# Vector-engine ordering of the per-block gate column in the expert loop

A Trainium2 kernel in raw Bass, reviewed for correctness before it was run.

## The reference

~~~python
import jax, jax.numpy as jnp
from jax import lax
import numpy as np
D_MODEL = 1024
BATCH = 1
SEQ = 2048
DEPTH = 1
CHUNK = 64
MIX_WIDTH = D_MODEL
HEAD_DIM = 64
SB_WIDTH = MIX_WIDTH // 2
SB_HEADS = SB_WIDTH // HEAD_DIM
RW_WIDTH = MIX_WIDTH - SB_WIDTH
RW_HEADS = RW_WIDTH // HEAD_DIM
DECAY_LORA = 32
AAA_LORA = 32
GATE_LORA = 96
Q_BLOCK = 128
SB_COLS = 3 * SB_WIDTH
RW_COLS = 3 * RW_WIDTH + DECAY_LORA + AAA_LORA + GATE_LORA
IN_COLS = SB_COLS + RW_COLS
N_GROUPS = 4
EXPERTS_PER_GROUP = 8
N_EXPERTS = N_GROUPS * EXPERTS_PER_GROUP
TOP_K = 2
D_EXPERT = 512
EXPERT_BLOCK = 128
NORM_EPS = 1e-6
LN_X_EPS = 64e-5
kernel_name = 'hybrid_stickbreak_rwkv7_hmoe_block'
def rms_norm(x, gain):
    xf = x.astype(jnp.float32)
    y = xf * lax.rsqrt(jnp.mean(xf * xf, axis=-1, keepdims=True) + NORM_EPS)
    return (y * gain.astype(jnp.float32)).astype(x.dtype)
def stick_breaking_attention(q, k, v):
    S, d = q.shape[2], q.shape[3]
    scale = d ** -0.5
    outs = []
    for blk in range(S // Q_BLOCK):
        t0 = blk * Q_BLOCK
        end = t0 + Q_BLOCK
        z = jnp.einsum('bhtd,bhsd->bhts', q[:, :, t0:end], k[:, :, :end]).astype(jnp.float32) * scale
        t_idx = t0 + jnp.arange(Q_BLOCK)[:, None]
        s_idx = jnp.arange(end)[None, :]
        causal = s_idx < t_idx
        log_keep = jnp.where(causal, jax.nn.log_sigmoid(-z), 0.0)
        suffix = lax.cumsum(log_keep, axis=3, reverse=True)
        after = jnp.concatenate([suffix[..., 1:], jnp.zeros_like(suffix[..., :1])], axis=-1)
        weights = jnp.where(causal, jnp.exp(jax.nn.log_sigmoid(z) + after), 0.0)
        outs.append(jnp.einsum('bhts,bhsd->bhtd', weights.astype(v.dtype), v[:, :, :end]))
    return jnp.concatenate(outs, axis=2)
def token_shift(p, mu):
    prev = jnp.pad(p, ((0, 0), (1, 0), (0, 0)))[:, :-1]
    return p + (prev - p) * mu
def rwkv7_time_mix(p, mu, w0, w_up, a0, a_up, g_up, k_k, k_a, r_k, ln_w, ln_b):
    B, S, _ = p.shape
    f32 = jnp.float32
    pf = token_shift(p.astype(f32), mu.astype(f32))
    c = RW_WIDTH
    r = pf[..., :c]
    k = pf[..., c:2 * c]
    v = pf[..., 2 * c:3 * c]
    wd = pf[..., 3 * c:3 * c + DECAY_LORA]
    ad = pf[..., 3 * c + DECAY_LORA:3 * c + DECAY_LORA + AAA_LORA]
    gd = pf[..., 3 * c + DECAY_LORA + AAA_LORA:]
    w = -jax.nn.softplus(-(w0.astype(f32) + jnp.tanh(wd) @ w_up.astype(f32))) - 0.5
    decay = jnp.exp(-jnp.exp(w))
    a = jax.nn.sigmoid(a0.astype(f32) + ad @ a_up.astype(f32))
    g = jax.nn.sigmoid(gd) @ g_up.astype(f32)
    heads = lambda t: t.reshape(B, S, RW_HEADS, HEAD_DIM)
    r, k, v, decay, a = heads(r), heads(k), heads(v), heads(decay), heads(a)
    kk = k * k_k.astype(f32).reshape(RW_HEADS, HEAD_DIM)
    kk = kk / jnp.maximum(jnp.sqrt(jnp.sum(kk * kk, axis=-1, keepdims=True)), 1e-12)
    k = k * (1.0 + (a - 1.0) * k_a.astype(f32).reshape(RW_HEADS, HEAD_DIM))
    xs = tuple(jnp.moveaxis(t, 1, 0) for t in (r, decay, k, v, -kk, kk * a))
    def step(state, inp):
        r_t, w_t, k_t, v_t, a_t, b_t = inp
        sa = jnp.einsum('bhvk,bhk->bhv', state, a_t)
        state = (state * w_t[:, :, None, :] + sa[..., None] * b_t[:, :, None, :]
                 + v_t[..., None] * k_t[:, :, None, :])
        return state, jnp.einsum('bhvk,bhk->bhv', state, r_t)
    state0 = jnp.zeros((B, RW_HEADS, HEAD_DIM, HEAD_DIM), f32)
    _, y = lax.scan(step, state0, xs)
    y = jnp.moveaxis(y, 0, 1)
    mean = jnp.mean(y, axis=-1, keepdims=True)
    var = jnp.mean(jnp.square(y - mean), axis=-1, keepdims=True)
    yn = ((y - mean) * lax.rsqrt(var + LN_X_EPS) * ln_w.astype(f32).reshape(RW_HEADS, HEAD_DIM)
          + ln_b.astype(f32).reshape(RW_HEADS, HEAD_DIM))
    bonus = jnp.sum(r * k * r_k.astype(f32), axis=-1, keepdims=True) * v
    out = (yn + bonus).reshape(B, S, c) * g
    return out.astype(p.dtype)
def hierarchical_moe(h, w_rg, w_re, w_g, w_u, w_d):
    B, S, D = h.shape
    hf = h.reshape(-1, D)
    n_tok = B * S
    group_logits = (hf @ w_rg).astype(jnp.float32)
    group_prob = jax.nn.softmax(group_logits, axis=-1)
    group_idx = jnp.argmax(group_logits, axis=-1).astype(jnp.int32)
    group_gate = jnp.take_along_axis(group_prob, group_idx[:, None], axis=-1)
    exp_logits = (hf @ w_re).astype(jnp.float32).reshape(n_tok, N_GROUPS, EXPERTS_PER_GROUP)
    in_group = jnp.take_along_axis(exp_logits, group_idx[:, None, None], axis=1)[:, 0]
    top_p, top_i = lax.top_k(jax.nn.softmax(in_group, axis=-1), TOP_K)
    gates = group_gate * top_p / jnp.sum(top_p, axis=-1, keepdims=True)
    eid = (group_idx[:, None] * EXPERTS_PER_GROUP + top_i.astype(jnp.int32)).reshape(-1)
    n_slot = n_tok * TOP_K
    order = jnp.argsort(eid).astype(jnp.int32)
    sorted_eid = eid[order]
    counts = jnp.zeros((N_EXPERTS,), jnp.int32).at[eid].add(1)
    padded = (counts + EXPERT_BLOCK - 1) // EXPERT_BLOCK * EXPERT_BLOCK
    pad_end = jnp.cumsum(padded).astype(jnp.int32)
    pad_start = pad_end - padded
    start = jnp.cumsum(counts).astype(jnp.int32) - counts
    dest_sorted = pad_start[sorted_eid] + jnp.arange(n_slot, dtype=jnp.int32) - start[sorted_eid]
    slot_dest = jnp.zeros((n_slot,), jnp.int32).at[order].set(dest_sorted)
    n_rows = (n_slot + EXPERT_BLOCK - 1) // EXPERT_BLOCK * EXPERT_BLOCK + N_EXPERTS * EXPERT_BLOCK
    n_blocks = n_rows // EXPERT_BLOCK
    token_of_slot = jnp.arange(n_slot, dtype=jnp.int32) // TOP_K
    buf = jnp.zeros((n_rows, D), h.dtype).at[slot_dest].set(hf[token_of_slot])
    block_start = jnp.arange(n_blocks, dtype=jnp.int32) * EXPERT_BLOCK
    block_eid = jnp.minimum(jnp.sum((pad_end[None, :] <= block_start[:, None]).astype(jnp.int32), axis=1),
                            N_EXPERTS - 1)
    def expert_block(args):
        xb, e = args
        return (jax.nn.silu(xb @ w_g[e]) * (xb @ w_u[e])) @ w_d[e]
    out = lax.map(expert_block, (buf.reshape(n_blocks, EXPERT_BLOCK, D), block_eid)).reshape(n_rows, D)
    y = jnp.sum(out[slot_dest].reshape(n_tok, TOP_K, D) * gates[..., None].astype(h.dtype), axis=1)
    return y.reshape(B, S, D)
def setup_inputs(seed: int = 0) -> dict:
    key = jax.random.key(seed)
    ks = jax.random.split(key, 24)
    L = DEPTH
    f32 = jnp.float32
    nrm = lambda k, shape: jax.random.normal(k, shape, f32)
    lin = lambda k, shape, fan_in: nrm(k, shape) * fan_in ** -0.5
    return {
        'x': nrm(ks[0], (BATCH, SEQ, D_MODEL)),
        'norm1_gain': 1.0 + 0.1 * nrm(ks[1], (L, D_MODEL)),
        'w_in': lin(ks[2], (L, D_MODEL, IN_COLS), D_MODEL),
        'sb_q_gain': 1.0 + 0.1 * nrm(ks[3], (L, HEAD_DIM)),
        'sb_k_gain': 1.0 + 0.1 * nrm(ks[4], (L, HEAD_DIM)),
        'rw_shift_mu': jax.random.uniform(ks[5], (L, RW_COLS), f32),
        'rw_w0': jax.random.uniform(ks[6], (L, RW_WIDTH), f32, minval=-6.5, maxval=-1.5),
        'rw_w_up': 0.1 * lin(ks[7], (L, DECAY_LORA, RW_WIDTH), DECAY_LORA),
        'rw_a0': 0.1 * nrm(ks[8], (L, RW_WIDTH)),
        'rw_a_up': lin(ks[9], (L, AAA_LORA, RW_WIDTH), AAA_LORA),
        'rw_g_up': lin(ks[10], (L, GATE_LORA, RW_WIDTH), GATE_LORA),
        'rw_k_k': 0.85 + 0.05 * nrm(ks[11], (L, RW_WIDTH)),
        'rw_k_a': 1.0 + 0.05 * nrm(ks[12], (L, RW_WIDTH)),
        'rw_r_k': 0.1 * nrm(ks[13], (L, RW_HEADS, HEAD_DIM)),
        'rw_ln_w': 1.0 + 0.1 * nrm(ks[14], (L, RW_WIDTH)),
        'rw_ln_b': 0.02 * nrm(ks[15], (L, RW_WIDTH)),
        'w_out': lin(ks[16], (L, MIX_WIDTH, D_MODEL), MIX_WIDTH),
        'norm2_gain': 1.0 + 0.1 * nrm(ks[17], (L, D_MODEL)),
        'w_router_group': lin(ks[18], (L, D_MODEL, N_GROUPS), D_MODEL),
        'w_router_expert': lin(ks[19], (L, D_MODEL, N_EXPERTS), D_MODEL),
        'w_exp_gate': lin(ks[20], (L, N_EXPERTS, D_MODEL, D_EXPERT), D_MODEL),
        'w_exp_up': lin(ks[21], (L, N_EXPERTS, D_MODEL, D_EXPERT), D_MODEL),
        'w_exp_down': lin(ks[22], (L, N_EXPERTS, D_EXPERT, D_MODEL), D_EXPERT),
    }
def reference(x, norm1_gain, w_in, sb_q_gain, sb_k_gain, rw_shift_mu, rw_w0, rw_w_up, rw_a0,
              rw_a_up, rw_g_up, rw_k_k, rw_k_a, rw_r_k, rw_ln_w, rw_ln_b, w_out, norm2_gain,
              w_router_group, w_router_expert, w_exp_gate, w_exp_up, w_exp_down):
    B, S, _ = x.shape
    for l in range(DEPTH):
        h = rms_norm(x, norm1_gain[l])
        proj = h @ w_in[l]
        sb = proj[..., :SB_COLS]
        q = rms_norm(sb[..., :SB_WIDTH].reshape(B, S, SB_HEADS, HEAD_DIM), sb_q_gain[l]).transpose(0, 2, 1, 3)
        k = rms_norm(sb[..., SB_WIDTH:2 * SB_WIDTH].reshape(B, S, SB_HEADS, HEAD_DIM), sb_k_gain[l]).transpose(0, 2, 1, 3)
        v = sb[..., 2 * SB_WIDTH:].reshape(B, S, SB_HEADS, HEAD_DIM).transpose(0, 2, 1, 3)
        sb_out = stick_breaking_attention(q, k, v).transpose(0, 2, 1, 3).reshape(B, S, SB_WIDTH)
        rw_out = rwkv7_time_mix(proj[..., SB_COLS:], rw_shift_mu[l], rw_w0[l], rw_w_up[l], rw_a0[l],
                                rw_a_up[l], rw_g_up[l], rw_k_k[l], rw_k_a[l], rw_r_k[l],
                                rw_ln_w[l], rw_ln_b[l])
        mix = jnp.concatenate([sb_out, rw_out], axis=-1)
        x = x + mix @ w_out[l]
        h2 = rms_norm(x, norm2_gain[l])
        x = x + hierarchical_moe(h2, w_router_group[l], w_router_expert[l],
                                 w_exp_gate[l], w_exp_up[l], w_exp_down[l])
    return x
_drawn_inputs = setup_inputs
def setup_inputs(seed=0):
    import zlib
    import numpy as np
    out = dict(_drawn_inputs(seed))
    spreads = {}
    factors = {'rw_w_up': 7.651, 'rw_ln_b': 3.108}
    for name, (base, spread) in spreads.items():
        noise = np.random.default_rng([zlib.crc32(name.encode()), seed]).standard_normal(out[name].shape)
        drawn = base * np.exp(spread * noise) if base else spread * noise
        out[name] = __import__('jax').numpy.asarray(drawn.astype(out[name].dtype))
    for name, factor in factors.items():
        out[name] = (out[name] * factor).astype(out[name].dtype)
    return out
~~~

## The kernel before

This version failed with a data race:

~~~text
RaceCondition: Single-core race (core 0)
READ(gate70) without proper synchronization with prior op WRITE(gate70) which is DVE instruction #1685, but this READ is only synchronized with DVE instructions through #1684.
Prior Instruction I-22630 : DVE TensorCopy out=[dt.float32@gate70_set:[[1, 128], [1, 1]]] in=[dt.float32@gate_all_set:[[196, 128], [1, 1]]] 
Current Instruction I-22636 : DVE TensorScalarPtr wait:S[p7_silu_ready]>=1 out=[dt.float32@h7_set:[[128, 128], [1, 128]]] in=[dt.float32@sil_set:[[128, 128], [1, 128]], dt.float32@gate70_set:[[1, 128], [1, 1]], dt.float32@up_ps7_set:[[512, 128], [1, 128]]] op0=AluOpType.mult reverse0=False op1=AluOpType.mult reverse1=False apply_transpose=False is_tensor_scalar_addr=False is_scalar_tensor_tensor=True is_tensor_tensor_scan=False negate_second_output=False  update:S[p7_h_ready]++1
~~~

Parts that the change does not touch are left out, as marked.

~~~python
from contextlib import ExitStack
import concourse.bass as bass
from concourse import mybir
F32 = mybir.dt.float32
I32 = mybir.dt.int32
U32 = mybir.dt.uint32
ALU = mybir.AluOpType
ACT = mybir.ActivationFunctionType
AX_X = mybir.AxisListType.X
P = 128
SEQ, D = 2048, 1024
NT = SEQ // P
KT = D // P
HD = 64
SBW = D // 2
SB_COLS = 3 * SBW
LW, LA, LG = 32, 32, 96
RW_COLS = 3 * SBW + LW + LA + LG
IN_COLS = SB_COLS + RW_COLS
PAIRS = SBW // P
N_GROUPS, PER_GROUP = 4, 8
NE = N_GROUPS * PER_GROUP
FF = 512
ROWS = 32
MAX_BLOCKS = 2 * SEQ // ROWS + 2 * NE
SLOTS = 3
TABLE = MAX_BLOCKS + 4
NORM_EPS, LN_X_EPS = 1e-6, 64e-5
EXP_HALF = 0.6065306597126334
class Program:
    def __init__(self, nc, stack):
        self.nc, self.stack = nc, stack
        self.gates_passed = [stack.enter_context(nc.semaphore("gates_passed"))] * 2
CREDIT = 16
# ... lines 35 to 40 left out
def makers(nc, ctx, program):
    def sb(name, shape, dt=F32):
        return ctx.enter_context(nc.sbuf_tensor(name, shape, dt))
    def pb(name, shape):
        return ctx.enter_context(nc.psum_tensor(name, shape, F32))
    def sem(name):
        return program.stack.enter_context(nc.semaphore(name))
# ... lines 48 to 289 left out
def project_channels(nc, ctx, program, front, w_in, rw_shift_mu, pT_dram, rec, load_first_pair):
    sb, pb, sem = makers(nc, ctx, program)
    h_all = front.h_all
    NFULL = RW_COLS // P
    REST = RW_COLS - NFULL * P
    LOOPED = NFULL // 2 * 2
    GT = 512
    NG = SEQ // GT
# ... lines 298 to 311 left out
    NCH = NFULL + 1
# ... lines 313 to 427 left out
class Sticks:
    CH = 512
# ... lines 430 to 449 left out
def stick_breaking(nc, ctx, program, front, qT_dram, kT_dram, v_dram, mixT_dram, rec, rec_inputs, mix):
    sb, pb, sem = makers(nc, ctx, program)
    plan = Sticks()
    CH = plan.CH
    steps, N, EACH, GROUPS = plan.steps, plan.N, plan.each, plan.groups
    KEPT = 3
    SCALE = HD ** -0.5
# ... lines 457 to 476 left out
    NCH, NG = RW_COLS // P + 1, SEQ // 512
# ... lines 478 to 642 left out
class Recurrence:
    C, GT = HD, 256
    NG, NC = SEQ // GT, GT // HD
    LEVELS = (2, 4, 8, 16, 32)
    NL = len(LEVELS)
    LORA = 3 * SBW
    STEPS = PAIRS // 2 * NG
    HS = [slice(0, HD), slice(HD, P)]
    W0, A0, KK, KA, NOT_KA, RK, LNW, LNB = range(8)
    N_WEIGHTS = 10 * 16
    def __init__(self, nc, ctx, program, pT_dram):
        sb, _, sem = makers(nc, ctx, program)
        C, GT, NL = self.C, self.GT, self.NL
# ... lines 656 to 697 left out
    def make_masks(self, pool):
        C = self.C
# ... lines 700 to 739 left out
def time_mixing(nc, program, rec, mixT_dram, mix, ps):
    with ExitStack() as ctx:
        sb, pb, sem = makers(nc, ctx, program)
        C, GT, NG, NC, NL, STEPS, HS = rec.C, rec.GT, rec.NG, rec.NC, rec.NL, rec.STEPS, rec.HS
        LORA, N_WEIGHTS = rec.LORA, rec.N_WEIGHTS
# ... lines 745 to 757 left out
        AR = sb("AR", [P, 3, 2, NC, 2, C])
# ... lines 759 to 762 left out
        XX = sb("XX", [P, 2, 2, 2, NC, C])
        ATl = sb("ATl", [P, NL, NC, C])
        T1 = sb("T1", [P, 2, NC, C])
        U, SA = sb("U", [P, 2, C]), sb("SA", [P, 2, C])
        S = sb("S_state", [P, 2, 2, C])
# ... lines 768 to 770 left out
        X, Y, Z, R = [ps[:, 2 * x:2 * x + 2, :] for x in range(4)]
# ... lines 772 to 798 left out
        with nc.Block() as block:
# ... lines 800 to 1131 left out
            def _(pe):
                TILES = [(st, HS[h], HS[h] if st == 0 else HS[1 - h]) for h in range(2) for st in range(2)]
# ... lines 1134 to 1246 left out
                FIRST, SECOND = [t for t in TILES if t[0] == 0], [t for t in TILES if t[0] == 1]
# ... lines 1248 to 1436 left out
class MixOut:
    def __init__(self, program, high, ps, w_out, mixT_dram):
        sem = lambda name: program.stack.enter_context(program.nc.semaphore(name))
# ... lines 1440 to 1459 left out
def mix_out_and_route(nc, program, E_all, ranks, gates, totals, x, norm2_gain, w_rg, w_re, experts, mix, ps, x1_dram, h2_dram):
    with ExitStack() as ctx:
        sb, pb, sem = makers(nc, ctx, program)
        NL = N_GROUPS + NE
# ... lines 1464 to 1486 left out
        E = sb("E", [P, 2, 2, NE])
# ... lines 1488 to 1691 left out
def place_slots(nc, program, E_all, ranks, totals, gates, n_blocks, first_block, n_pairs, from_all, to_all, gate_all):
    with ExitStack() as ctx:
        sb, pb, sem = makers(nc, ctx, program)
        QUARTERS = [slice(q * ROWS, (q + 1) * ROWS) for q in range(4)]
        LO, UP = QUARTERS[0], QUARTERS[1]
        SHIFT = ROWS.bit_length() - 1
# ... lines 1698 to 1719 left out
        PARTS = 4
        EACH = 2 * NT // PARTS
# ... lines 1722 to 1790 left out
                dve.drain()
                for part in range(PARTS):
                    cs = slice(part * EACH, (part + 1) * EACH)
                    dve.tensor_tensor(in_row[:, cs, :], count[:, 0:ROWS].unsqueeze(1).to_broadcast([P, EACH, ROWS]),
                                      part_f[:, cs].unsqueeze(2).to_broadcast([P, EACH, ROWS]), ALU.is_equal).then_inc(rows_ready, 1)
                    dve.tensor_tensor(in_block[:, cs, :], count[:, :].unsqueeze(1).to_broadcast([P, EACH, TABLE]),
                                      block_f[:, cs].unsqueeze(2).to_broadcast([P, EACH, TABLE]), ALU.is_equal)
                    dve.drain()
                    dve.tensor_tensor(row_token[:, cs, :], in_row[:, cs, :],
                                      token[:, cs].unsqueeze(2).to_broadcast([P, EACH, ROWS]), ALU.mult).then_inc(rows_ready, 1)
                dve.tensor_copy(total_i[:, :], ends[:, NE - 1:NE])
                dve.tensor_copy(n_blocks[:, 0:NE - 1], blocks[:, 0:NE - 1])
                dve.tensor_copy(first_block[:, :], starts[:, :])
                dve.tensor_scalar(quarter[:, :], quarter[:, :], SHIFT, None, ALU.arith_shift_right)
                dve.drain()
                dve.tensor_scalar(n_pairs[:, 0:1], total_i[:, :], 1, None, ALU.add)
                dve.tensor_scalar(n_pairs[:, 1:2], total_i[:, :], 1, None, ALU.subtract)
                dve.drain()
                dve.tensor_scalar(n_pairs[:, :], n_pairs[:, :], 1, None, ALU.arith_shift_right)
                dve.drain()
                dve.tensor_copy(even[:, :], n_pairs[:, 0:1])
                dve.drain()
                dve.tensor_scalar(even[:, :], even[:, :], 2.0, None, ALU.mult)
                dve.drain()
                dve.tensor_tensor(even[:, :], even[:, :], starts[:, NE - 1:NE], ALU.subtract)
                dve.drain()
                dve.tensor_copy(n_blocks[:, NE - 1:NE], even[:, :])
                dve.wait_ge(tabled, 1)
                dve.scalar_tensor_tensor(empty[:, :], token_ps[LO, 0:TABLE], 0.0, spare[:, :], ALU.is_equal, ALU.mult)
                dve.tensor_copy(gate_f[UP, :], gate_ps[UP, 0:TABLE])
                dve.drain()
                dve.scalar_tensor_tensor(to_f[:, :], token_ps[LO, 0:TABLE], -1.0, empty[:, :], ALU.add, ALU.add).then_inc(to_ready, 1)
                dve.wait_ge(spread_done, 1)
                dve.tensor_copy(to_row[:, :], to_ps[:, 0:TABLE])
                dve.tensor_copy(gate_all[:, :], all_ps[:, 0:TABLE])
                dve.drain()
                dve.tensor_scalar(from_all[:, :], to_row[:, :], SEQ - 1, None, ALU.min)
                dve.tensor_scalar(to_all[:, :], to_row[:, :], 2, None, ALU.arith_shift_left)
                dve.drain()
                dve.tensor_scalar(from_all[:, :], from_all[:, :], 2, None, ALU.arith_shift_left)
                dve.tensor_tensor(to_all[:, :], to_all[:, :], quarter[:, :], ALU.add)
                dve.drain()
                dve.tensor_tensor(from_all[:, :], from_all[:, :], quarter[:, :], ALU.add)
                dve.drain()
def run_experts(nc, program, n_blocks, first_block, n_pairs, from_all, to_all, gate_all, experts, h2_dram, out):
    with ExitStack() as ctx:
        sb, pb, sem = makers(nc, ctx, program)
        FT = FF // P
        QUARTERS = [slice(q * ROWS, (q + 1) * ROWS) for q in range(4)]
        wg, wu, wd = experts.wg, experts.wu, experts.wd
        gu_loaded, d_loaded = experts.gu_loaded, experts.d_loaded
        take = [sb(f"take7{j}", [P, 1], I32) for j in range(2)]
        put = [sb(f"put7{j}", [P, 1], I32) for j in range(2)]
        gate = [sb(f"gate7{j}", [P, 1]) for j in range(2)]
        xg = [sb(f"xg{j}", [P, D // 4]) for j in range(2)]
        xT = sb("xT", [P, KT * ROWS])
        sil = sb("sil", [P, P])
        h = sb("h7", [P, P])
        hT = sb("hT7", [P, FT * ROWS])
        y = [sb(f"y7{j}", [P, D // 4]) for j in range(2)]
        warm = sb("warm7", [P, 1])
        gate_ps, up_ps, y_ps = [pb(n, [P, 512]) for n in ("gate_ps7", "up_ps7", "y_ps7")]
        names = "rows_known h_ready gate_done up_done silu_ready hT_ready y_done y_copied".split()
        rows_known, h_ready, gate_done, up_done, silu_ready, hT_ready, y_done, y_copied = [sem(f"p7_{n}") for n in names]
        gathered = [sem(f"p7_gathered{j}") for j in range(2)]
        stored = [sem(f"p7_stored{j}") for j in range(2)]
        on_pe, on_pool = program.gates_passed
        h2_quarters = h2_dram.rearrange("t (q d) -> (t q) d", q=4)
        out_quarters = out.rearrange("t (q d) -> (t q) d", q=4)
        def start_of(eng, e):
            return eng.value_load(first_block[0:1, bass.ds(e, 1)], min_val=0, max_val=MAX_BLOCKS - 2)
        def count_of(eng, e):
            return eng.value_load(n_blocks[0:1, bass.ds(e, 1)], min_val=2, max_val=SEQ // ROWS + 1)
        def pairs_of(eng):
            return eng.value_load(n_pairs[0:1, 0:1], min_val=NE, max_val=MAX_BLOCKS // 2)
        def last_pair(eng):
            return eng.value_load(n_pairs[0:1, 1:2], min_val=NE - 1, max_val=MAX_BLOCKS // 2 - 1)
        def pairs_of_blocks(eng, pairs, one_block):
            for b in range(4):
                one_block(b, b % 2, b // 2, first=(b == 0))
            with eng.Fori(2, pairs) as i:
                for j in range(2):
                    one_block(i * 2 + j, j, i, first=False)
        give_credit(nc, y_copied)
        with nc.Block() as block:
            @block.sync
            def _(sp):
                def refill(e, s):
                    sp.wait_ge(y_done, start_of(sp, e + 1))
                    experts.load(sp, e + SLOTS, s)
                experts.load(sp, SLOTS - 1, SLOTS - 1)
                with sp.Fori(0, (NE - SLOTS) // SLOTS) as i:
                    for s in range(SLOTS):
                        refill(i * SLOTS + s, s)
                for e in range((NE - SLOTS) // SLOTS * SLOTS, NE - SLOTS):
                    refill(e, e % SLOTS)
            @block.gpsimd
            def _(pool):
                def gather(j):
                    pool.indirect_dma_start(out=xg[j][:, :], out_offset=None, in_=h2_quarters[:, :],
                                            in_offset=bass.IndirectOffsetOnAxis(ap=take[j][:, 0:1], axis=0)).then_inc(gathered[j], 16)
                def add(b, j):
                    pool.wait_ge(y_copied, b * 2 + CREDIT + 2)
                    pool.sem_inc(on_pool, 1)
                    pool.indirect_dma_start(out=out_quarters[:, :], out_offset=bass.IndirectOffsetOnAxis(ap=put[j][:, 0:1], axis=0),
                                            in_=y[j][:, :], in_offset=None, compute_op=ALU.add).then_inc(stored[j], 16)
                def one_block(b, j, i, first):
                    pool.wait_ge(h_ready, b + 3)
                    pool.sem_inc(on_pool, 1)
                    gather(j)
                    add(b, j)
                pool.wait_ge(rows_known, 2)
                for j in range(2):
                    gather(j)
                for j in range(2):
                    pool.wait_ge(h_ready, j + 1)
                    gather(j)
                last = last_pair(pool)
                pairs_of_blocks(pool, last, one_block)
                for j in range(2):
                    add(last * 2 + j, j)
                for j in range(2):
                    pool.wait_ge(gathered[j], last * 16 + 32)
                    pool.sem_inc(on_pool, 1)
                    pool.wait_ge(stored[j], last * 16 + 16)
                    pool.sem_inc(on_pool, 1)
                pool.drain()
            @block.tensor
            def _(pe):
                def project(to_ps, w, done):
                    for k in range(KT):
                        for q in range(4):
                            last = pe.matmul(to_ps[QUARTERS[q], 0:P], xT[:, k * ROWS:(k + 1) * ROWS], w[:, k, q * P:(q + 1) * P],
                                             start=(k == 0), stop=(k == KT - 1))
                    last.then_inc(done, 1)
                def gate_up(b, s):
                    pe.wait_ge(h_ready, b + 1)
                    project(gate_ps, wg[s], gate_done)
                    project(up_ps, wu[s], up_done)
                def down(b, s):
                    pe.wait_ge(hT_ready, b + 1)
                    pe.wait_ge(y_copied, b * 2 + CREDIT)
                    for k in range(FT):
                        for q in range(4):
                            last = pe.matmul(y_ps[QUARTERS[q], 0:256], hT[:, k * ROWS:(k + 1) * ROWS], wd[s][:, k, q * 256:(q + 1) * 256],
                                             start=(k == 0), stop=(k == FT - 1))
                    last.then_inc(y_done, 1)
                def weights_of(s, n):
                    pe.wait_ge(gu_loaded[s], n * 128 + 128)
                    pe.wait_ge(d_loaded[s], n * 64 + 64)
                    pe.sem_inc(on_pe, 1)
                def rest_of_expert(e, start, s):
                    with pe.Fori(1, count_of(pe, e)) as n:
                        gate_up(start + n, s)
                        down(start + n - 1, s)
                def one_expert(e, s, n):
                    start = start_of(pe, e)
                    weights_of(s, n)
                    gate_up(start, s)
                    down(start - 1, (s - 1) % SLOTS)
                    rest_of_expert(e, start, s)
                weights_of(0, 0)
                gate_up(0, 0)
                rest_of_expert(0, 0, 0)
                with pe.Fori(0, (NE - 1) // SLOTS) as i:
                    for x in range(SLOTS):
                        one_expert(i * SLOTS + x + 1, (x + 1) % SLOTS, i + (x + 1) // SLOTS)
                for e in range((NE - 1) // SLOTS * SLOTS + 1, NE):
                    one_expert(e, e % SLOTS, e // SLOTS)
                down(last_pair(pe) * 2 + 1, (NE - 1) % SLOTS)
            @block.scalar
            def _(act):
                def copy_y(b, j, i):
                    act.wait_ge(y_done, b + 1)
                    if not isinstance(i, int) or i > 0:
                        act.wait_ge(stored[j], i * 16)
                    act.copy(y[j][:, :], y_ps[:, 0:256]).then_inc(y_copied, 1)
                def one_block(b, j, i, first):
                    if j == 0:
                        act.activation(warm[:, :], gate_all[:, 0:1], ACT.Silu)
                    act.wait_ge(gate_done, b + 1)
                    act.activation(sil[:, :], gate_ps[:, 0:P], ACT.Silu).then_inc(silu_ready, 1)
                    if not first:
                        copy_y(b - 1, 1 - j, i - 1 + j)
                pairs_of_blocks(act, pairs_of(act), one_block)
                last = last_pair(act)
                copy_y(last * 2 + 1, 1, last)
            @block.vector
            def _(dve):
                def next_rows(j, b):
                    return dve.tensor_copy(take[j][:, :], from_all[:, bass.ds(b, 1)])
                def turn_rows(j, i):
                    dve.wait_ge(gathered[j], i * 16 + 16)
                    dve.transpose(xT[:, :], xg[j][:, :])
                def number_rows(b, j, i):
                    if not isinstance(i, int) or i > 0:
                        dve.wait_ge(stored[j], i * 16)
                    dve.tensor_copy(put[j][:, :], to_all[:, bass.ds(b, 1)]).then_inc(y_copied, 1)
                def one_block(b, j, i, first):
                    dve.tensor_copy(gate[j][:, :], gate_all[:, bass.ds(b, 1)])
                    dve.wait_ge(up_done, b + 1)
                    turn_rows(1 - j, i + j)
                    next_rows(1 - j, b + 3)
                    dve.wait_ge(silu_ready, b + 1)
                    dve.scalar_tensor_tensor(h[:, :], sil[:, :], gate[j][:, :], up_ps[:, 0:P], ALU.mult, ALU.mult).then_inc(h_ready, 1)
                    dve.drain()
                    if not first:
                        dve.wait_ge(y_done, b)
                    dve.transpose(hT[:, :], h[:, :]).then_inc(hT_ready, 1)
                    number_rows(b, j, i)
                for j in range(2):
                    next_rows(j, j).then_inc(rows_known, 1)
                turn_rows(0, 0)
                next_rows(0, 2).then_inc(h_ready, 1)
                pairs_of_blocks(dve, pairs_of(dve), one_block)
def hybrid_block(nc, x, norm1_gain, w_in, sb_q_gain, sb_k_gain, rw_shift_mu, rw_w0, rw_w_up, rw_a0, rw_a_up, rw_g_up,
                 rw_k_k, rw_k_a, rw_r_k, rw_ln_w, rw_ln_b, w_out, norm2_gain, w_router_group, w_router_expert,
                 w_exp_gate, w_exp_up, w_exp_down, out):
    def dram(name, shape, dt=F32):
        return nc.dram_tensor(name, shape, dt, kind="Internal").ap()
    qT, kT, v = dram("qT", (SBW, SEQ)), dram("kT", (SBW, SEQ)), dram("v", (SEQ + 1, SBW))
    pT = dram("pT", (RW_COLS, SEQ))
    mixT = dram("mixT", (D, SEQ))
    h2 = dram("h2", (SEQ, D))
    rows = out[0]
    with ExitStack() as stack:
        program = Program(nc, stack)
        high = stack.enter_context(nc.sbuf_tensor("high", [P, 10 * D], F32))
        banks = ExitStack()
        ps = banks.enter_context(nc.psum_tensor("ps", [P, 8, 512], F32))
        mix = MixOut(program, high, ps, w_out, mixT)
        with ExitStack() as ctx:
            rec = Recurrence(nc, ctx, program, pT)
            rec_inputs = (rw_w0, rw_w_up, rw_a0, rw_a_up, rw_g_up, rw_k_k, rw_k_a, rw_r_k, rw_ln_w, rw_ln_b)
            project_and_attend(nc, program, high, ps, rec, rec_inputs, mix, x, norm1_gain, w_in, sb_q_gain, sb_k_gain, rw_shift_mu, qT, kT, v, pT, mixT)
            time_mixing(nc, program, rec, mixT, mix, ps)
        with ExitStack() as ctx:
            sb, _, _ = makers(nc, ctx, program)
            gates = sb("gates", [P, 2 * NT])
            n_blocks, first_block, n_pairs = sb("n_blocks", [P, NE], I32), sb("first_block", [P, NE], I32), sb("n_pairs", [P, 2], I32)
            from_all, to_all = sb("from_all", [P, TABLE], I32), sb("to_all", [P, TABLE], I32)
            gate_all = sb("gate_all", [P, TABLE])
            experts = ExpertWeights(nc, ctx, program, w_exp_gate, w_exp_up, w_exp_down)
            with ExitStack() as routing:
                sb, _, _ = makers(nc, routing, program)
                E_all, ranks, totals = sb("E_all", [P, 2 * NT, NE]), sb("ranks", [P, 2 * NT]), sb("totals", [P, NE])
                mix_out_and_route(nc, program, E_all, ranks, gates, totals, x, norm2_gain, w_router_group, w_router_expert, experts, mix, ps, rows, h2)
                banks.close()
                place_slots(nc, program, E_all, ranks, totals, gates, n_blocks, first_block, n_pairs, from_all, to_all, gate_all)
            sb, _, _ = makers(nc, ctx, program)
            experts.add_slot(sb, SLOTS - 1, home=high)
            run_experts(nc, program, n_blocks, first_block, n_pairs, from_all, to_all, gate_all, experts, h2, rows)
_INPUTS = ("x norm1_gain w_in sb_q_gain sb_k_gain rw_shift_mu rw_w0 rw_w_up rw_a0 rw_a_up rw_g_up rw_k_k rw_k_a rw_r_k "
           "rw_ln_w rw_ln_b w_out norm2_gain w_router_group w_router_expert w_exp_gate w_exp_up w_exp_down").split()
def kernel(**inputs):
    import concourse.bacc as bacc
    import numpy as np
    from concourse.bass_utils import run_bass_kernel_spmd
    nc = bacc.Bacc("TRN2", target_bir_lowering=False, num_devices=1)
    arrays, aps = {}, []
    for name in _INPUTS:
        a = np.ascontiguousarray(inputs[name])
        arrays[f"in_{name}"] = a
        aps.append(nc.dram_tensor(f"in_{name}", a.shape, mybir.dt.from_np(a.dtype), kind="ExternalInput").ap())
    out = nc.dram_tensor("out", (1, SEQ + 2 * ROWS, D), F32, kind="ExternalOutput").ap()
    hybrid_block(nc, *aps, out)
    r = run_bass_kernel_spmd(nc, [arrays], core_ids=[0])
    return r.results[0]["out"][:, 0:SEQ]
~~~

## The change

Each expert block scales its hidden activations by a per-row gate. VectorE copies that gate from `gate_all` into the double-buffered `gate[j]` and then uses it as the pointer scalar of a fused multiply. The change drains VectorE right after the copy, so the gate has landed before `scalar_tensor_tensor` reads it. The drain comes ahead of the `up_done` wait, where the engine would normally be idle while TensorE works.

~~~diff
--- before.py
+++ after.py
@@ -1987,8 +1987,9 @@
                         dve.wait_ge(stored[j], i * 16)
                     dve.tensor_copy(put[j][:, :], to_all[:, bass.ds(b, 1)]).then_inc(y_copied, 1)
                 def one_block(b, j, i, first):
                     dve.tensor_copy(gate[j][:, :], gate_all[:, bass.ds(b, 1)])
+                    dve.drain()
                     dve.wait_ge(up_done, b + 1)
                     turn_rows(1 - j, i + j)
                     next_rows(1 - j, b + 3)
                     dve.wait_ge(silu_ready, b + 1)
~~~

## The check

The check is the build for the chip, then a run in the instruction-level simulator with its race detector on. The run must end, and the outputs must be finite and agree with the reference within bounds. The ways it can end:

A. it passes
B. a data race: two accesses to the same memory (SBUF, PSUM or DRAM) that nothing orders, a PSUM bank conflict among them
C. a semaphore race: a wait that different increments can meet, or an increment or clear that is not ordered with a wait and can change what the wait sees
D. deadlock or hang: instructions wait on each other for ever, whether the build finds the cycle, the simulator stops, or the run times out
E. NaN or inf turns up in an output or on the way
F. wrong values: finite, but they differ from the reference by more than the check allows
G. a read of memory that was never written or still holds another tile's data, or an access out of bounds
H. the build refuses the kernel: no space, an operand or instruction that the hardware rules do not allow, or a check of the builder such as low-precision accumulation
I. the chip stops the program with an error

## The review, before the run

**The reported race.** The copy into `gate[j]` and the later `scalar_tensor_tensor` both run on VectorE. The skill page on VectorE says program order does not make a same-engine read of a fresh `[P,1]` scalar safe. The added `dve.drain()` sits between them on every trip, static and looped. This race is closed. The same drain orders the rewrite of `h` behind the previous block's reads.

**Checked and found safe**
- `h_ready`: VectorE is the only producer. It is 1 after the prologue and b+2 after block b. `gate_up(b)` waits b+1, which covers the `xT` transpose and the reads of `gate_ps` and `up_ps`.
- `sil`: rewritten only after `gate_done` b+2, which follows the multiply of block b.
- `xT`: overwritten after `up_done` b+1.
- `hT`: overwritten after `y_done` b.
- `h` into the `hT` transpose: drained.
- `take`, `xg`, `gathered`: one gather in flight per semaphore. The last trip needs (pairs+1)·16, and Pool issues 2+last = pairs+1 gathers per buffer.
- `put[j]`, `y[j]` reuse: each waits `stored[j]` at i·16.
- Indices: `b + 3` reaches at most MAX_BLOCKS+2, inside TABLE = MAX_BLOCKS+4.
- PSUM: `gate_ps`, `up_ps` and `y_ps` each fill one bank of their own.
- Numerics: the gate multiplies the rows of `h`, which commutes with the down projection.

**Least trusted: `y_copied`.** Two engines increment it without order between them. VectorE does so in `number_rows`: `dve.tensor_copy(put[j][:, :], ...).then_inc(y_copied, 1)`. ScalarE does so in `copy_y`: `act.copy(y[j][:, :], y_ps[:, 0:256]).then_inc(y_copied, 1)`. Call these n(b) and c(b). Two consumers read the sum:
- `add(b)` waits `b * 2 + CREDIT + 2` and needs n(b) and c(b).
- `down(b)` waits `b * 2 + CREDIT` and needs c(b-1), so that `y_ps` is free.

The sum identifies those increments only if VectorE cannot run a block ahead of ScalarE. Take the start, assuming the unseen `give_credit` leaves 16:
- n(0) raises the value to 17.
- c(0) runs in ScalarE's block 1, after `y_done >= 1`.
- n(1) runs in VectorE's block 1, after `silu_ready >= 2`, `y_done >= 1` and the `hT` transpose. Its `stored` wait is skipped because i is 0.

Nothing orders c(0) against n(1), and either one takes the value to 18. `add(0)` and `down(1)` both wait for 18. If n(1) arrives first, Pool sends `y[0]` while ScalarE is still writing it. TensorE may likewise overwrite `y_ps` once `hT_ready >= 2` holds, which it does before n(1).

Later trips keep the same shape. n(b+1) needs `y_done >= b+1` and `stored` from `add(b-1)`, and neither implies c(b). The other waits do not help: Pool's `h_ready >= b+3` proves the multiply of block b+1 and what came before it, but not c(b).

The timing is close. If both engines wake on the same `y_done`, the cycle table on the VectorE skill page gives ScalarE (172+256)/1.2 ≈ 357 ns for its copy. VectorE's 128-column transpose plus one-column copy come to about 255 ns if costed as plain ops. The put increment could therefore land first.

The earlier run stopped at the block 0 multiply, before any `y_copied` wait beyond the initial credit mattered, so its report says nothing about this counter. The added drain does not touch this ordering. A separate semaphore for `put`, or a VectorE wait for the previous y copy before its increment, would remove the ambiguity.

**What remains open.** A detector that follows only the order that occurred would accept the run if ScalarE always wins. One that asks which increments can meet a wait would reject it. If it reports the accesses instead, it would name `y7` or `y_ps7` as a data race.

Chances: A 0.35, B 0.17, C 0.40, D 0.02, E 0.01, F 0.02, G 0.02, H 0.01, I 0.00.

Forecast: C.

## The result

The version failed with a semaphore race.

~~~text
SemaphoreRace: Pool (I-21311) waits for semaphore $250 p7_y_copied >= 18, which can be met by Activation (I-22555) (incremented it to 18) and also by DVE (I-22652) (incremented it to 19): on hardware the wait may pass after either.
~~~

## The repair

A later version passed the same check. Against the failing version:

~~~diff
--- before.py
+++ after.py
@@ -1884,19 +1884,21 @@
                         refill(i * SLOTS + s, s)
                 for e in range((NE - SLOTS) // SLOTS * SLOTS, NE - SLOTS):
                     refill(e, e % SLOTS)
             @block.gpsimd
             def _(pool):
                 def gather(j):
                     pool.indirect_dma_start(out=xg[j][:, :], out_offset=None, in_=h2_quarters[:, :],
                                             in_offset=bass.IndirectOffsetOnAxis(ap=take[j][:, 0:1], axis=0)).then_inc(gathered[j], 16)
                 def add(b, j):
-                    pool.wait_ge(y_copied, b * 2 + CREDIT + 2)
+                    pool.wait_ge(rows_known, b + 3)
+                    pool.sem_inc(on_pool, 1)
+                    pool.wait_ge(y_copied, b + CREDIT + 1)
                     pool.sem_inc(on_pool, 1)
                     pool.indirect_dma_start(out=out_quarters[:, :], out_offset=bass.IndirectOffsetOnAxis(ap=put[j][:, 0:1], axis=0),
                                             in_=y[j][:, :], in_offset=None, compute_op=ALU.add).then_inc(stored[j], 16)
                 def one_block(b, j, i, first):
                     pool.wait_ge(h_ready, b + 3)
                     pool.sem_inc(on_pool, 1)
                     gather(j)
                     add(b, j)
                 pool.wait_ge(rows_known, 2)
@@ -1923,19 +1925,19 @@
                             last = pe.matmul(to_ps[QUARTERS[q], 0:P], xT[:, k * ROWS:(k + 1) * ROWS], w[:, k, q * P:(q + 1) * P],
                                              start=(k == 0), stop=(k == KT - 1))
                     last.then_inc(done, 1)
                 def gate_up(b, s):
                     pe.wait_ge(h_ready, b + 1)
                     project(gate_ps, wg[s], gate_done)
                     project(up_ps, wu[s], up_done)
                 def down(b, s):
                     pe.wait_ge(hT_ready, b + 1)
-                    pe.wait_ge(y_copied, b * 2 + CREDIT)
+                    pe.wait_ge(y_copied, b + CREDIT)
                     for k in range(FT):
                         for q in range(4):
                             last = pe.matmul(y_ps[QUARTERS[q], 0:256], hT[:, k * ROWS:(k + 1) * ROWS], wd[s][:, k, q * 256:(q + 1) * 256],
                                              start=(k == 0), stop=(k == FT - 1))
                     last.then_inc(y_done, 1)
                 def weights_of(s, n):
                     pe.wait_ge(gu_loaded[s], n * 128 + 128)
                     pe.wait_ge(d_loaded[s], n * 64 + 64)
                     pe.sem_inc(on_pe, 1)
@@ -1979,19 +1981,19 @@
             def _(dve):
                 def next_rows(j, b):
                     return dve.tensor_copy(take[j][:, :], from_all[:, bass.ds(b, 1)])
                 def turn_rows(j, i):
                     dve.wait_ge(gathered[j], i * 16 + 16)
                     dve.transpose(xT[:, :], xg[j][:, :])
                 def number_rows(b, j, i):
                     if not isinstance(i, int) or i > 0:
                         dve.wait_ge(stored[j], i * 16)
-                    dve.tensor_copy(put[j][:, :], to_all[:, bass.ds(b, 1)]).then_inc(y_copied, 1)
+                    dve.tensor_copy(put[j][:, :], to_all[:, bass.ds(b, 1)]).then_inc(rows_known, 1)
                 def one_block(b, j, i, first):
                     dve.tensor_copy(gate[j][:, :], gate_all[:, bass.ds(b, 1)])
                     dve.drain()
                     dve.wait_ge(up_done, b + 1)
                     turn_rows(1 - j, i + j)
                     next_rows(1 - j, b + 3)
                     dve.wait_ge(silu_ready, b + 1)
                     dve.scalar_tensor_tensor(h[:, :], sil[:, :], gate[j][:, :], up_ps[:, 0:P], ALU.mult, ALU.mult).then_inc(h_ready, 1)
                     dve.drain()
~~~

## Which parts matter

Each of these was run through the same check:

- only the part of the repair at lines 1893 to 1893 (from `pool.wait_ge(y_copied, b * 2 + CREDIT + 2)`) of the failing version: failed with a semaphore race ("SemaphoreRace: PE (I-21592) waits for semaphore $250 p7_y_copied >= 18, which can be met by Activation (I-22563) (incremented it to 18) and also by DVE (I-22660) (incremented it to 19): on hardware the wait may pass after either.")
- only the part of the repair at lines 1932 to 1932 (from `pe.wait_ge(y_copied, b * 2 + CREDIT)`) of the failing version: failed with a semaphore race, as before
- only the part of the repair at lines 1988 to 1988 (from `dve.tensor_copy(put[j][:, :], to_all[:, bass.ds(b, 1)]).then_inc(y_cop`) of the failing version: deadlocked ("DeadlockException: Deadlock detected! / simulate(): machine quiescent with 45 timeline(s) still parked — deadlock: /   core 0 I-21311: parked on SemWait { wait: SyncWait { sync_type: semaphore, id: 250, ant_name: Some("p7_y_copied"), wait_mode: sem_ge_imm, wait_value: Some(18), wait_reg: None }, receive_overhead_ns: 8 }")
- the repair without its part at lines 1893 to 1893 (from `pool.wait_ge(y_copied, b * 2 + CREDIT + 2)`) of the failing version: deadlocked ("DeadlockException: Deadlock detected! / simulate(): machine quiescent with 42 timeline(s) still parked — deadlock: /   core 0 I-21321: parked on SemWait { wait: SyncWait { sync_type: semaphore, id: 250, ant_name: Some("p7_y_copied"), wait_mode: sem_ge_imm, wait_value: Some(20), wait_reg: None }, receive_overhead_ns: 8 }")
- the repair without its part at lines 1932 to 1932 (from `pe.wait_ge(y_copied, b * 2 + CREDIT)`) of the failing version: deadlocked ("DeadlockException: Deadlock detected! / simulate(): machine quiescent with 45 timeline(s) still parked — deadlock: /   core 0 I-21325: parked on SemWait { wait: SyncWait { sync_type: semaphore, id: 250, ant_name: Some("p7_y_copied"), wait_mode: sem_ge_imm, wait_value: Some(18), wait_reg: None }, receive_overhead_ns: 8 }")
- the repair without its part at lines 1988 to 1988 (from `dve.tensor_copy(put[j][:, :], to_all[:, bass.ds(b, 1)]).then_inc(y_cop`) of the failing version: failed with a data race ("PsumBankConflict: PSUM bank conflict (core 0): PE WRITE(y_ps7) and the earlier Activation READ(y_ps7) both use PSUM bank 2, partitions 0-31, and nothing orders them: the earlier instruction is Activation instruction #1258 and engine PE is only synchronized with Activation instructions through #1257. Two engines may not access one 2048-byte PSUM bank within the same 32-partition quadrant at the same time, reads included and whether or not their bytes overlap (here partitions 0-127 on Activation and 0-31 on PE): the bank is one single-ported RAM per partit")

## Why

**The fault.** Two engines raise `y_copied` in the expert loop, and nothing orders ScalarE's increment for one block against VectorE's for the next. VectorE raises it in `number_rows`: `dve.tensor_copy(put[j][:, :], ...).then_inc(y_copied, 1)`. ScalarE raises it in `copy_y`: `act.copy(y[j][:, :], y_ps[:, 0:256]).then_inc(y_copied, 1)`. Call the increments for block b n(b) and c(b).

`add(b, j)` waits for `b * 2 + CREDIT + 2`. It means "n(b) and c(b) have happened", but it only tests a sum.

**The arithmetic.** With `CREDIT = 16`, `add(0)` waits for 18. In the run n(0) gave 17, c(0) gave 18 (the Activation in the message) and n(1) gave 19 (the DVE).

Before n(1), VectorE's block 1 waits for `up_done` at 2, `gathered[0]` at 32, `silu_ready` at 2 and `y_done` at 1. Its `stored` wait is skipped because `i` is 0. None of these follows c(0), whose own wait in `copy_y` is `y_done` at 1. Had n(1) come first, it would have made 18 and Pool would have passed without c(0).

The order in this run was the wanted one. The checker refused because nothing enforces it.

**The second consumer.** `down(1)` waits for `1 * 2 + 16 = 18` to know that c(0) has read `y_ps`. The run of the line-1893 part alone shows it: PE's wait for 18 is named, with the same two engines.

**The repair.** VectorE's increment moves to `rows_known`, whose other increments are VectorE's own two in the prologue. So n(b) makes `rows_known` b+3, which `add` now waits for. `y_copied` is left to ScalarE: c(b) makes it b+17. `add` waits for `b + CREDIT + 1` and `down` for `b + CREDIT`. Each value above the credit then names one increment, so this cures the order and does not merely silence the check.

**The three parts belong together.**
- Line 1988 alone: `y_copied` stands at 17 after c(0). Pool stops in `add(0)` at 18. On PE, `down(1)` also wants 18, but only c(1) could supply it, and c(1) waits for `y_done` at 2, which `down(1)` itself must raise.
- Without 1932: the same cycle on PE. The Pool wait for 18 is now that of `add(1)`, which wants c(1) and so waits on the stuck `down(1)`.
- Without 1893: `add(1)` waits for 20, which is c(3). ScalarE holds c(3) back until `stored[1]` reaches 16, which `add(1)` must give.
- Without 1988: VectorE still raises `y_copied`, while `down(1)` waits for only 17. n(0) alone meets that, which fits the reported PSUM conflict on `y_ps7` between PE's write and ScalarE's read.
- Line 1932 alone leaves the Pool wait as it was, and the race stays.

**What has nothing to do with it.** The added `dve.drain()` orders the copy into `gate[j]` before its use. The earlier `gate70` race is no longer reported, and the passing version keeps the drain. It orders nothing between VectorE and ScalarE. It let the run reach this older fault.

**Not settled.** No run separates the added `pool.sem_inc(on_pool, 1)` from its neighbouring waits, so whether it is needed is open. The lines of `give_credit` are left out; the values 18 and 19 fit a credit of 16.

## On a chip

It could do harm: if n(1) came before c(0), Pool could add `y[0]` while ScalarE was still writing it, and PE could write the `y_ps` bank while ScalarE read it, which the Trainium skill's page "PSUM — Partial Sum Buffer" says ends in status 1004 with wrong data. This rests on the code and that page. No chip run is shown, and PE's `gate_up(2)` and Pool's `gather(0)` stand before those accesses, so how often it would strike is unknown.

## The review in hindsight

The review was right in cause and letter. The deciding step was to give the two increments names and list the waits in front of each: "Nothing orders c(0) against n(1), and either one takes the value to 18." It found the same wait that the tool named, and `down(1)` as the second victim, which the part runs confirm. It also saw why the earlier report, which stopped at block 0's multiply, proved nothing about this counter.

One smaller point was loose, and one suggested cure needs a caveat. "TensorE may likewise overwrite `y_ps` once `hT_ready >= 2` holds" skips that PE runs `gate_up(2)` before `down(1)`. That orders nothing against c(0), but it adds time.

The second suggested cure, a VectorE wait before its increment, would keep two producers on one counter. n(0) and c(0) would stay unordered, because `hT_ready` is raised before n(0), so either could still be the one that reaches 18, although by the code 18 would then need both. Whether the checker accepts that is not run. The first suggestion, a separate semaphore for `put`, is in substance what the repair does with `rows_known`.

## What to carry to other kernels

When two engines increment one semaphore, write down for each wait value every increment that could be the one to reach it, including those of the next trip. If a different set of increments could also meet the wait, order the engines there or give each its own counter. When a producer moves to another counter, recompute every wait on the old one in the same edit, and give each consumer that needed that producer a wait on the new one; here every incomplete form of the repair that was run still failed, by deadlock, semaphore race or PSUM conflict. A fix for an early race can expose a later one, so trace past the point where the earlier run stopped.
